# A change to a kernel

A Trainium2 kernel in raw Bass. Each change is traced through the code before it is run; then its result is given, and at the end why.

## The inputs

From the reference program:

~~~python
D_MODEL = 1024
BATCH = 1
SEQ = 512
DEPTH = 4
N_MIXERS = 3
N_A_LAYERS = (DEPTH + 2) // 3
N_B_LAYERS = (DEPTH + 1) // 3
N_C_LAYERS = DEPTH // 3
HEAD_DIM = 64
EPS = 1e-6
A_GROUPS = ((128, 1), (512, 4), (2048, 16))
A_N_GROUPS = len(A_GROUPS)
A_HEADS = 8
A_BLOCK = 128
A_IN = 3 * A_N_GROUPS * A_HEADS * HEAD_DIM
A_OUT = A_HEADS * HEAD_DIM
B_HEADS = 16
B_KV_HEADS = 4
B_IDX_HEADS = 8
B_IDX_DIM = 64
B_TOPK_MAX = 256
B_BLOCK = 128
B_SPLITS = (B_HEADS * HEAD_DIM, B_KV_HEADS * HEAD_DIM, B_KV_HEADS * HEAD_DIM,
            B_IDX_HEADS * B_IDX_DIM, B_IDX_DIM, B_IDX_HEADS)
B_IN = sum(B_SPLITS)
B_OUT = B_HEADS * HEAD_DIM
C_HEADS = 8
C_KDIM = 128
C_VDIM = 128
C_CONV = 4
C_CHUNK = 64
C_CONV_CH = 2 * C_HEADS * C_KDIM + C_HEADS * C_VDIM
C_SPLITS = (C_CONV_CH, C_HEADS * C_VDIM, C_HEADS, C_HEADS)
C_IN = sum(C_SPLITS)
C_OUT = C_HEADS * C_VDIM
D_FF = 4 * D_MODEL
NUM_BUCKETS = 32
MAX_DISTANCE = 2048
A_BIAS_COLS = A_N_GROUPS * A_HEADS
def setup_inputs(seed: int = 0) -> dict:
    key = jax.random.key(seed)
    ks = jax.random.split(key, 21)
    def nrm(k, shape, scale):
        return jax.random.normal(k, shape, jnp.float32) * scale
    def gain(k, shape):
        return 1.0 + 0.05 * jax.random.normal(k, shape, jnp.float32)
    dt = jnp.exp(jax.random.uniform(ks[20], (N_C_LAYERS, C_HEADS), jnp.float32, math.log(1e-3), math.log(1e-1)))
    return {
        'x': nrm(ks[0], (BATCH, SEQ, D_MODEL), 1.0),
        'rel_bias': nrm(ks[1], (NUM_BUCKETS, N_BIAS_COLS), 0.5),
        'norm_mix': gain(ks[2], (DEPTH, D_MODEL)),
        'norm_mlp': gain(ks[3], (DEPTH, D_MODEL)),
        'mlp_w1': nrm(ks[4], (DEPTH, D_MODEL, D_FF), D_MODEL ** -0.5),
        'mlp_w2': nrm(ks[5], (DEPTH, D_FF, D_MODEL), D_FF ** -0.5),
        'a_w_in': nrm(ks[6], (N_A_LAYERS, D_MODEL, A_IN), D_MODEL ** -0.5),
        'a_q_gain': gain(ks[7], (N_A_LAYERS, HEAD_DIM)),
        'a_k_gain': gain(ks[8], (N_A_LAYERS, HEAD_DIM)),
        'a_w_out': nrm(ks[9], (N_A_LAYERS, A_OUT, D_MODEL), A_OUT ** -0.5),
        'b_w_in': nrm(ks[10], (N_B_LAYERS, D_MODEL, B_IN), D_MODEL ** -0.5),
        'b_q_gain': gain(ks[11], (N_B_LAYERS, HEAD_DIM)),
        'b_k_gain': gain(ks[12], (N_B_LAYERS, HEAD_DIM)),
        'b_w_out': nrm(ks[13], (N_B_LAYERS, B_OUT, D_MODEL), B_OUT ** -0.5),
        'c_w_in': nrm(ks[14], (N_C_LAYERS, D_MODEL, C_IN), D_MODEL ** -0.5),
        'c_conv_w': nrm(ks[15], (N_C_LAYERS, C_CONV, C_CONV_CH), C_CONV ** -0.5),
        'c_a_log': jnp.log(jax.random.uniform(ks[16], (N_C_LAYERS, C_HEADS), jnp.float32, 1.0, 16.0)),
        'c_dt_bias': jnp.log(jnp.expm1(dt)),
        'c_o_gain': gain(ks[17], (N_C_LAYERS, C_VDIM)),
        'c_w_out': nrm(ks[18], (N_C_LAYERS, C_OUT, D_MODEL), C_OUT ** -0.5),
    }
def setup_inputs(seed=0):
    import zlib
    import numpy as np
    out = dict(_drawn_inputs(seed))
    spreads = {}
    factors = {'a_q_gain': 4.203, 'a_k_gain': 4.045, 'b_q_gain': 8.0, 'b_k_gain': 8.0, 'c_o_gain': 3.905}
    for name, (base, spread) in spreads.items():
        noise = np.random.default_rng([zlib.crc32(name.encode()), seed]).standard_normal(out[name].shape)
        drawn = base * np.exp(spread * noise) if base else spread * noise
        out[name] = __import__('jax').numpy.asarray(drawn.astype(out[name].dtype))
    for name, factor in factors.items():
        out[name] = (out[name] * factor).astype(out[name].dtype)
    return out
~~~

## The kernel

This version passes the check below. Parts that the changes do not touch are left out, as marked.

~~~python
import math
from contextlib import ExitStack
import concourse.bass as bass
import numpy as np
from concourse import mybir
F32 = mybir.dt.float32
F32R = mybir.dt.float32r
ALU = mybir.AluOpType
ACT = mybir.ActivationFunctionType
AX = mybir.AxisListType
P = 128
TOK = 512
NB = TOK // P
DM = 1024
CT = DM // P
DEPTH = 4
FF = 4 * DM
QUARTERS = FF // DM
CW = 256
EPS = 1e-6
HD = 64
A_HEADS, A_GROUPS = 8, ((128, 1), (512, 4), (2048, 16))
A_PAIRS = A_HEADS // 2
B_HEADS, B_KV, B_IDX = 16, 4, 8
TOPK = 128
C_HEADS = 8
BUCKETS = 32
BIAS_COLS = len(A_GROUPS) * A_HEADS + B_HEADS
MASKED = -1.0e30
TAKEN = -3.0e38
RW_B = TOK + P
A_NEAR, A_FAR, RW = RW_B, RW_B + 384, RW_B + 640
# ... lines 33 to 50 left out
NPARAM = G_CONV + 4 * 3 * C_HEADS
M_ID, M_ONES, M_HALVES = 0, 1, 2
M_CAUSAL, M_DECAY, M_PAST, M_LEVEL = 3, 4, 5, 6
# ... lines 54 to 59 stand in the diff
    for i in range(DEPTH):
        kind = KINDS[i]
        if kind == 0:
# ... lines 63 to 77 left out
def trunk(nc, x_in, rel_bias, params, c_gates, masks, bucket_rows, bias_mask, mlp_w1, mlp_w2,
          a_w_in, a_w_out, b_w_in, b_w_out, c_w_in, c_w_out, out, layers=range(DEPTH)):
    CHUNKS = [c for c in plan() if c[1] in layers]
# ... lines 81 to 90 left out
    def added(li, mlp):
        mixers = [CT if KINDS[i] == 2 else 2 * CT for i in layers]
        return CT * (1 + li * QUARTERS) + sum(mixers[:li + mlp])
    with ExitStack() as ctx:
        def sb(name, shape, dt=F32):
            return ctx.enter_context(nc.sbuf_tensor(name, shape, dt))
        def sem(name):
            return ctx.enter_context(nc.semaphore(name))
        x = sb("x", [P, CT, TOK])
        h_hi, h_lo = sb("h_hi", [P, CT, TOK], F32R), sb("h_lo", [P, CT, TOK], F32R)
# ... lines 101 to 104 left out
        par = sb("par", [P, NPARAM])
        com = sb("com", [P, COMMON_MASKS, P])
        halves_r = sb("halves_r", [P, P], F32R)
        eps_col, eps2_col, eps2p_col = (sb(name, [P, 1]) for name in ("eps_col", "eps2_col", "eps2p_col"))
        ident, ones, halves, causal = (com[:, k, :] for k in range(COMMON_MASKS))
        sq = [sb(f"sq{k}", [P, TOK])[:] for k in range(2)]
        ss, rs, em = (sb(name, [P, TOK])[:] for name in ("ss", "rs", "em"))
# ... lines 112 to 115 left out
        def part(n):
            a = arena[:, taken[0]:taken[0] + n]
            taken[0] += n
            assert taken[0] <= ARENA, taken[0]
            return a
# ... lines 121 to 123 left out
        relu_t = [part(TOK) for _ in range(2)]
        gsq = [part(TOK) for _ in range(2)]
        x_tok = part(NB * DM).rearrange("p (b n) -> p b n", b=NB)
        bias_rows = part(RW)
# ... lines 128 to 140 stand in the diff
        ln_done, rs_done = sem("ln_done"), sem("rs_done")
        hh_done, hl_done = sem("hh_done"), sem("hl_done")
        relu_done, gsq_done = sem("relu_done"), sem("gsq_done")
# ... lines 144 to 149 left out
        bias_mm, bias_added, bias_saved = sem("bias_mm"), sem("bias_added"), sem("bias_saved")
# ... lines 151 to 155 left out
        y_done = sem("y_done")
        yh_done, yl_done = sem("yh_done"), sem("yl_done")
        iw_turned, iw_ready = sem("iw_turned"), sem("iw_ready")
# ... lines 159 to 165 stand in the diff
        aln_done, alse_done, adelta_done = sem("aln_done"), sem("alse_done"), sem("adelta_done")
        aclamp_done, aexp_done, amix_step = sem("aclamp_done"), sem("aexp_done"), sem("amix_step")
        ay_done = sem("ay_done")
# ... lines 169 to 291 left out
        def norm_gain(m):
            return (G_MIX if m % 2 == 0 else G_MLP) + CT * layers[m // 2]
# ... lines 294 to 315 left out
        def b_masked(u):
            f, z, _ = b_unit(u)
# ... lines 318 to 324 left out
        def b_ended(i, s):
            lo, hi = b_fill(s)
# ... lines 327 to 349 left out
        def a_ended(i, G):
            lo, hi = a_share(G)
            return [x for j, x in enumerate(a_tiles(i)) if lo < 24 * j + 24 <= hi] if G >= 0 else []
# ... lines 353 to 357 left out
            return m.rearrange("p (j r) -> p r j", r=NB)
        def tanh_index(h, k):
# ... lines 360 to 365 stand in the diff
            def load(n, dst, src):
                sp.dma_start(dst, src).then_inc(raw_loaded[n % 2], 16)
            def rows(w, c0, cols, kt=CT, r0=0):
                return w[r0:r0 + kt * P, c0:c0 + cols].rearrange("(k p) n -> p k n", p=P)
            def chunk(n):
                stage, i, k, kt, _ = CHUNKS[n]
                r = raw[n % 2]
                wide = r.rearrange("p k n -> p (k n)").rearrange("p (k n) -> p k n", n=DM)
                if n >= 2:
                    sp.wait_ge(w_lo_done, n - 1)
# ... lines 376 to 385 left out
                elif stage == "bo":
                    z, c0 = k // 2, TOK * (k % 2)
                    for s in range(2):
                        r0 = (8 * z + 4 * s) * HD
                        src = b_w_out[0][r0:r0 + 4 * HD, c0:c0 + TOK].rearrange("(t p) n -> p t n", p=HD)
# ... lines 391 to 420 left out
            def mlp_chunks(i, n0, q):
                c_up = [sp.snap(q * DM + k * CW) for k in range(4)]
                r_down = c_up[0]
                free = [sp.snap(q * 8 + (n0 + k - 1)) for k in range(8)]
                for k in range(8):
                    if k < 4:
                        src = mlp_w1[i][:, bass.ds(c_up[k], CW)]
                    else:
                        src = mlp_w2[i][bass.ds(r_down, DM), (k - 4) * CW:(k - 3) * CW]
# ... lines 430 to 449 stand in the diff
                value = n + 1 if value is None else value
                pool.wait_ge(w_hi_done, value)
                s = n % 2
                for c in range(lo, hi, 2):
# ... lines 454 to 459 stand in the diff
                if m + 2 < N:
                    split(m + 2)
            def qk_scale(kind, Q, dst):
                pool.wait_ge(qrs_done, Q + 1)
                nc.gpsimd.tensor_tensor(dst, dst, mem[kind]["rs"], ALU.mult).then_inc(qk_ready, 1)
# ... lines 465 to 473 left out
                def part(G):
                    for k, n, t in a_ended(i, G - 1):
                        qk_scale(0, a_q(i, k, n, t), a_qk_tile(k, t - tile0[n]))
# ... lines 477 to 499 left out
            def mixer_b(i):
                n0, Q = first_chunk["bkw", i], q_first[i]
                def masked(u):
# ... lines 503 to 508 left out
                    nc.gpsimd.tensor_tensor(btm[t % 2][:, :, 0:n], bbias[f % 2][:, :, TOK - n:TOK],
                                            score[b].unsqueeze(1).to_broadcast([P, 2, n]), ALU.add).then_inc(tm_done, 1)
                pool.wait_ge(copied, copy_first[i] + 1)
                pool.wait_ge(rs_done, 2 * list(layers).index(i) + 1)
# ... lines 513 to 551 left out
            nc.gpsimd.memset(eps_col[:], EPS).then_inc(scaled, 1)
            nc.gpsimd.memset(eps2_col[:], EPS * EPS).then_inc(scaled, 1)
            nc.gpsimd.memset(eps2p_col[:], EPS * EPS * P).then_inc(scaled, 1)
# ... lines 555 to 574 left out
        def _(act):
            def rounding(n, raw_v=None, lin_v=None):
# ... lines 577 to 582 left out
                nc.scalar.activation(w_hi[s][:], raw[s][:], ACT.Copy).then_inc(w_hi_done, 1)
# ... lines 584 to 586 left out
            def prepare(m, c, x0):
                act.wait_ge(x_added, x0 + c + 1)
                gain = norm_gain(m) + c
                nc.scalar.activation(h_hi[:, c, :], x[:, c, :], ACT.Copy, scale=par[:, gain:gain + 1]).then_inc(hh_done, 1)
                if c >= 2 and on_pe(m):
                    act.wait_ge(sq_summed, summed_before(m) + c - 1)
# ... lines 593 to 598 stand in the diff
                if attention:
                    nc.scalar.activation(em, stat_bank[:], ACT.Identity, bias=eps2_col[:], scale=EPS / DM)
                    cols = rs_col[:, 0:2 * NB if kind == 0 else NB]
                    ins = nc.scalar.activation(cols, bank[6][:, 0:2 * NB if kind == 0 else NB], ACT.Ln,
                                               bias=eps_col[:], scale=1.0 / DM)
                if kind != 0:
                    ins = nc.scalar.activation(rs, stat_bank[:], ACT.Ln, bias=eps_col[:], scale=1.0 / DM)
                ins.then_inc(ln_done, 1)
                act.wait_ge(ln_done, m + 1)
                if attention:
                    ins = nc.scalar.activation(cols, cols, ACT.Exp, scale=-0.5)
                if kind != 0:
                    ins = nc.scalar.activation(rs, rs, ACT.Exp, scale=-0.5)
                ins.then_inc(rs_done, 1)
# ... lines 613 to 620 left out
            def hidden(j, g):
# ... lines 622 to 624 left out
                nc.scalar.activation(gsq[j % 2], relu_t[j % 2], ACT.Square).then_inc(gsq_done, 1)
                act.wait_ge(gsq_done, g[j + 1])
                nc.scalar.activation(g_hi[:, j, :], gsq[j % 2], ACT.Copy).then_inc(gh_done, 1)
            def mlp(li, i, m):
                n = first_chunk["mlp", i]
                T, G, X = tile0[n], 8 * QUARTERS * li, added(li, True)
# ... lines 631 to 643 left out
                G, X, n = G + 8 * q, X + 8 * q, n + 8 * q
# ... lines 645 to 649 left out
            def copy_tile(t, dst, src, **kw):
                act.wait_ge(lin_done, t + 1)
                nc.scalar.activation(dst, src, ACT.Copy, **kw).then_inc(copied, 1)
# ... lines 653 to 656 left out
            def qk_tile(kind, t, Q, dst, gain, query):
# ... lines 658 to 670 left out
                nc.scalar.activation(blocks(dst), src, ACT.Copy, scale=par[:, gain:gain + 1]).then_inc(q_evac, 1)
            def values(t, c, dst, far=False):
# ... lines 673 to 678 left out
                ins.then_inc(copied, 1)
            def sq_high(Q):
# ... lines 681 to 683 left out
                nc.scalar.activation(sq_parts(Q)[0], mem[0]["sq"][0], ACT.Copy).then_inc(qhi_done, 1)
            def qk_rms(kind, Q):
# ... lines 686 to 689 left out
                nc.scalar.activation(r, stat_bank[:], ACT.Ln, scale=1.0 / HD).then_inc(qln_done, 1)
                act.wait_ge(qln_done, Q + 1)
                nc.scalar.activation(r, r, ACT.Exp, scale=-0.5).then_inc(qrs_done, 1)
            def load_pair_bias(i, f):
                F = first_pair[i] + f
                if F >= 2:
                    act.wait_ge(al_done, 16 * (F - 1))
                for half in range(2):
                    for row, off, n, c in ((0, 0, 2 * P, A_NEAR), (1, 2 * P, P, A_FAR), (2, 3 * P, P, A_FAR)):
                        src = bass.AP(bias_dram.tensor, (row * A_HEADS + 2 * f + half) * RW + c, [[1, P], [1, n]])
                        nc.scalar.dma_start(abias[f % 2][:, half, off:off + n], src).then_inc(abias_loaded[f % 2], 16)
            def mixer_a(li, i):
# ... lines 702 to 710 left out
                def group_values(g):
                    n = chunk_at["av", i, 2 * g + 1]
                    for b in range(NB):
                        act.wait_ge(lin_done, tile0[n] + b // 2 + 1)
                        r = b + (NB if g else 0)
                        nc.scalar.activation(av[:, b, TOK * g:TOK * g + TOK], bank[2 + b][:], ACT.Copy,
                                             scale=rs_col[:, r:r + 1]).then_inc(copied, 1)
                def part(G):
                    for k, n, t in a_ended(i, G - 1):
                        qk_rms(0, a_q(i, k, n, t))
                    for x in a_ended(i, G):
                        qk(*x)
                        ended(*x)
                def probs(u):
                    f, c = u // A_PAIR_UNITS, 2 * (u % A_PAIR_UNITS)
                    for half in range(2):
                        act.wait_ge(al_done, 2 * (U0 + u) + half + 1)
                        t = al[u % 4][:, half, 0:P * a_blocks(u)]
                        nc.scalar.activation(t, t, ACT.Exp, bias=a_stat(f, 0)[:, c + half:c + half + 1], scale=-1.0,
                                             accum_out=a_stat(f, 1)[:, c + half:c + half + 1]).then_inc(ap_done, 1)
# ... lines 731 to 739 stand in the diff
                        qk_rms(0, Q + k - 1)
                    sq_high(Q + k)
# ... lines 742 to 747 left out
                for s in range(A_UNITS + 6):
# ... lines 749 to 755 left out
                    if 2 <= s < A_UNITS + 2 and s - 2 >= 3 * A_PAIR_UNITS:
# ... lines 757 to 759 left out
                        nc.scalar.activation(apt[u % 3], bank[4 + u % 2][:], ACT.Copy).then_inc(at_copied, 1)
                    if z == 2 and f:
                        act.wait_ge(aclamp_done, F0 + f)
                        nc.scalar.activation(asg, adl, ACT.Exp, scale=-1.0).then_inc(aexp_done, 1)
# ... lines 764 to 766 left out
                        nc.scalar.activation(asg, asg, ACT.Exp, scale=-1.0).then_inc(aexp_done, 1)
                    part(2 * s)
                    part(2 * s + 1)
                    if z == 4 and f:
                        act.wait_ge(ay_done, F0 + f)
                        nc.scalar.activation(g_hi[:, f - 1, :], o_near[(f - 1) % 2], ACT.Copy).then_inc(yh_done, 1)
                round_ahead(chunk_at["ao", i, 0])
            def mixer_b(li, i):
                n0, Q = first_chunk["bkw", i], q_first[i]
                t0 = tile0[n0]
                def load_bias(f):
                    if f >= 2:
                        act.wait_ge(l_done, 8 * (f - 1))
                    for half in range(2):
                        row = 3 * A_HEADS + 8 * (f // 4) + f % 4 + 4 * half
                        src = bass.AP(bias_dram.tensor, row * RW, [[1, P], [1, TOK]])
                        nc.scalar.dma_start(bbias[f % 2][:, half, :], src).then_inc(bbias_loaded[f % 2], 16)
                def index_relu(p):
# ... lines 785 to 788 left out
                    nc.scalar.activation(brelu[p % 6][:, 0:n], bank[2 + p % 2][:, 0:n], ACT.Relu,
                                         scale=HD ** -0.5).then_inc(idx_relu, 1)
# ... lines 791 to 868 left out
            def mixer_c(li, i):
# ... lines 870 to 913 left out
                def output_squares(h):
                    act.wait_ge(o_done, h + 1)
                    nc.scalar.activation(csq[0], bank[2][:], ACT.Square).then_inc(osq_done, 1)
                def output_norm(h):
                    act.wait_ge(osum_done, h + 1)
                    nc.scalar.activation(ors, sum_bank(h)[:], ACT.Ln, bias=eps2p_col[:], scale=1.0 / P).then_inc(oln_done, 1)
                    act.wait_ge(oln_done, h + 1)
                    nc.scalar.activation(ors, ors, ACT.Exp, scale=-0.5).then_inc(ors_done, 1)
                def high(h):
                    act.wait_ge(y32_done, h + 1)
                    nc.scalar.activation(g_hi[:, h, :], on, ACT.Copy).then_inc(yh_done, 1)
# ... lines 925 to 927 left out
                for h in range(C_HEADS):
# ... lines 929 to 938 left out
                    nc.scalar.activation(Tm, bk4(2), ACT.Copy).then_inc(t_init, 1)
                    if nxt:
                        c_tanh(i, [(h + 1, 1)])
                    for k in range(1, LEVELS):
                        act.wait_ge(w_done, 6 * h + k)
                        nc.scalar.activation(Wm, bk4(3), ACT.Copy).then_inc(w_copied, 1)
# ... lines 945 to 963 left out
                    nc.scalar.activation(wt, bk4(wt_bank(h)), ACT.Copy, scale=-1.0).then_inc(wt_copied, 1)
# ... lines 965 to 970 left out
                    if c == 1:
                        act.preload_act_table_set("natural_log_exp_and_others")
# ... lines 973 to 996 stand in the diff
                n0 = out_chunk(i)
# ... lines 998 to 1023 stand in the diff
                        if not on_pe(m):
                            sum_square(m, c - 1)
            def hidden(t, g):
                for j in range(8):
# ... lines 1028 to 1030 left out
                    nc.vector.scalar_tensor_tensor(relu_t[j % 2], lin_bank[j % 2][:], 0.0, rs, ALU.max,
                                                   ALU.mult).then_inc(relu_done, 1)
                    dve.wait_ge(gh_done, g[j + 1])
                    nc.vector.tensor_tensor(g_lo[:, j, :], gsq[j % 2], g_hi[:, j, :].bitcast(F32),
                                            ALU.subtract).then_inc(gl_done, 1)
            def mlp(li, i, m):
                T, G, X = tile0[first_chunk["mlp", i]], 8 * QUARTERS * li, added(li, True)
                dve.wait_ge(rs_done, 2 * li + 2)
                with dve.Fori(0, QUARTERS - 1) as q:
# ... lines 1040 to 1042 left out
                    for c in range(CT):
                        dve.wait_ge(lin_done, t[8 + c + 1])
                        nc.vector.tensor_tensor(x[:, c, :], x[:, c, :], lin_bank[c % 2][:], ALU.add).then_inc(x_added, 1)
# ... lines 1046 to 1049 left out
            def add_eps(kind, Q, query):
                sqs, blocks, e = mem[kind]["sq"], lambda m: m, em
                sq_ = sqs[Q % len(sqs)]
                if kind == 0:
                    what, far = query
                    blocks, e = by_block, by_class(em) if far else by_block(em)
                    if what == "query":
                        e = e[:, :, ::-1]
                elif query:
                    blocks, e = by_block, reversed_blocks(em)
                dve.wait_ge(qsq_raw, Q + 1)
                nc.vector.tensor_tensor(blocks(sq_), blocks(sq_), e, ALU.add).then_inc(qsq_done, 1)
            def sq_low(Q):
                hi, lo = sq_parts(Q)
                dve.wait_ge(qhi_done, opening[Q] + 1)
                nc.vector.tensor_tensor(lo, mem[0]["sq"][0], hi.bitcast(F32), ALU.subtract).then_inc(qlo_done, 1)
# ... lines 1066 to 1117 left out
                def part(G):
                    for k, n, t in a_ended(i, G):
                        add_eps(0, a_q(i, k, n, t), ("query" if t == tile0[n] else "key", k % 3 > 0))
# ... lines 1121 to 1310 left out
            def mixer_c(li, i):
# ... lines 1312 to 1366 left out
                for h in range(C_HEADS):
# ... lines 1368 to 1374 left out
                    ins.then_inc(age_done, 1)
# ... lines 1376 to 1430 left out
                for c in range(NB - 1):
                    state_step(LAST, c)
                    if c == 0:
# ... lines 1434 to 1465 stand in the diff
                s, j = n % 2, t - tile0[n]
                b = lin_bank[t % 2]
                a_hi, a_lo = acts
                steps = []
                if tok is None or tok == "quad":
                    cols = slice(P * j, P * j + P)
                    first = 0 if tok is None else kt * (CHUNKS[n][2] // 2)
                    for c in range(kt):
                        for w, a in ((w_hi, a_hi), (w_hi, a_lo), (w_lo, a_hi)):
                            if tok == "quad":
                                lhsT = w[s][:].rearrange("p k n -> p (k n)")[:, TOK * c + P * j:TOK * c + P * j + P]
                            else:
                                lhsT = w[s][:, c, cols]
                            steps.append((b[:], lhsT, a[:, first + c, :], first + c, len(steps) == 0,
                                          len(steps) == 3 * kt - 1))
                else:
                    for tb in (2 * j, 2 * j + 1):
                        for c in range(kt):
                            for z, (w, a) in enumerate(((w_hi, a_hi), (w_hi, a_lo), (w_lo, a_hi))):
                                lhsT = a[:, c, P * tb:P * tb + P]
# ... lines 1486 to 1492 stand in the diff
                for k in range(lo, hi):
# ... lines 1494 to 1499 stand in the diff
            H = (h_hi, h_lo)
            def norm(m, columns=False):
                pe.wait_ge(ss_added, ss_before(m) + 7)
                mm = nc.tensor.matmul(stat_bank[:], ones, ss, start=True, stop=True)
                if columns:
                    for b in range(2 * NB if columns == "classes" else NB):
                        cols = ss[:, P * b:P * b + P] if b < NB else by_class(ss)[:, b - NB, :]
                        mm = nc.tensor.matmul(bank[6][:, b:b + 1], cols, ones[:, 0:1], start=True, stop=True)
                mm.then_inc(norm_sum, 1)
            def out_ahead(i, j, lo, hi):
# ... lines 1510 to 1513 left out
            def square_sum(m, c):
                pe.wait_ge(sq_done, 8 * m + c + 1)
                mm = nc.tensor.matmul(stat_bank[:], ones, sq[c % 2], start=c == 0, stop=c == CT - 1)
                mm.then_inc(sq_summed if c < CT - 1 else norm_sum, 1)
            def joined(i, j, pairs, lo, hi):
# ... lines 1519 to 1521 left out
                if lo == 0:
                    pe.wait_ge(w_lo_done, n0 + 1)
                    pe.wait_ge(*evac[t - 2])
                for k in range(lo, hi):
                    f, z = pairs[k // 3], k % 3
                    if f >= 2 and z == 0:
                        pe.wait_ge(w_lo_done, n0 + 2)
# ... lines 1529 to 1536 left out
            def out_proj(li, i):
# ... lines 1538 to 1551 left out
                for k in range(4):
                    for j in range(2):
                        lo = 24 * (kt - 1) // kt if k == 0 else 0
                        product(n0 + k, tile0[n0 + k] + j, (g_hi, g_lo), kt, lo, 24, yl_done, y_first[i], None)
            def mlp_quarter(n, v_h, v_lo, v_x, v_relu, v_g, beside=None):
                for k in range(8):
                    s = (n + k) % 2
                    for j in range(2):
                        t = 2 * k + j
                        if j == 0:
                            pe.wait_ge(w_lo_done, v_lo[k])
                        if t < 2:
                            pe.wait_ge(x_added, v_x[t - 1])
                        elif t < 10:
                            pe.wait_ge(relu_done, v_relu[t - 1])
                        else:
                            pe.wait_ge(x_added, v_x[t - 9])
                        a_hi, a_lo = (h_hi, h_lo) if k < 4 else (g_hi, g_lo)
                        for c in range(CT):
                            if k == 0 and j == 0:
                                pe.wait_ge(hl_done, v_h + c + 1)
                            if k == 4 and j == 0:
                                pe.wait_ge(gl_done, v_g[c + 1])
                            for z, (w, a) in enumerate(((w_hi, a_hi), (w_hi, a_lo), (w_lo, a_hi))):
# ... lines 1576 to 1600 stand in the diff
                if Q:
                    pe.wait_ge(qln_done, Q)
                if spread[0]:
                    pe.wait_ge(aclamp_done, spread[0])
                summed[0] = Q + 1
                if Q in opening:
                    hi, lo = sq_parts(Q)
                    nc.tensor.matmul(stat_bank[:], halves_r[:], hi, start=True, stop=False)
                    nc.tensor.matmul(stat_bank[:], halves_r[:], lo, start=False, stop=True).then_inc(ssq_done, 1)
                    return
                sqs = mem[kind]["sq"]
                nc.tensor.matmul(stat_bank[:], halves, sqs[Q % len(sqs)], start=True, stop=True).then_inc(ssq_done, 1)
            def mixer_a(li, i):
# ... lines 1614 to 1620 stand in the diff
                            sum_qk(0, Q + 5)
                        pe.wait_ge(w_lo_done, n + 1)
                        s = n % 2
                        quads = [w[s][:].rearrange("p k n -> p (k n)").rearrange("p (k n) -> p k n", n=TOK)
                                 for w in (w_hi, w_lo)]
                        for b in range(NB):
                            if g and half == 0:
                                pe.wait_ge(copied, copy_first[i] + 4 * (g - 1) + b + 1)
                            for c in range(4):
                                for z, (w, a) in enumerate(((0, h_hi), (0, h_lo), (1, h_hi))):
# ... lines 1631 to 1636 left out
                def fill(G):
                    lo, hi = a_share(G)
# ... lines 1639 to 1644 left out
                def scores(u):
# ... lines 1646 to 1660 left out
                    else:
                        cols = slice(P * (z - NB), P * (z - NB) + P)
# ... lines 1663 to 1696 left out
                def difference(f):
# ... lines 1698 to 1700 left out
                    for z in range(A_PAIR_UNITS):
                        for half in range(2):
# ... lines 1703 to 1705 left out
                            mm = nc.tensor.matmul(out, lse[:, c:c + 1].to_broadcast([P, HD]), ident[:, ::-1], start=z == 0,
                                                  stop=z == A_PAIR_UNITS - 1)
                    mm.then_inc(adelta_done, 1)
                    spread[0] = F0 + f + 1
                for k in range(6):
                    n = chunk_at["aqk", i, k // 2]
# ... lines 1712 to 1720 stand in the diff
                for s in range(A_UNITS + 4):
                    f, z = divmod(s, A_PAIR_UNITS)
                    if 3 <= s < A_UNITS + 3:
# ... lines 1724 to 1730 left out
                    for j, lo, hi in A_EARLY.get(s, ()):
                        joined(i, j, (0, 1, 2), lo, hi)
# ... lines 1733 to 1836 left out
            def mixer_c(li, i):
# ... lines 1838 to 2008 left out
                for c in range(NB):
                    if c:
                        from_state(LAST, c)
                    if c < 3:
                        fill(C_HEADS, 15 + c, 16 + c)
# ... lines 2014 to 2046 stand in the diff
    part = np.log(d / np.float32(exact)) / np.float32(math.log(2048 / exact)) * np.float32(BUCKETS - exact)
    large = np.minimum(exact + part.astype(np.int32), BUCKETS - 1)
    return np.where(dist < exact, dist, large)
def constants():
    r, c = np.arange(P)[:, None], np.arange(P)[None, :]
    masks = np.zeros((NMASK, P, P), np.float32)
    masks[M_ID] = r == c
    masks[M_ONES] = 1.0
    masks[M_HALVES] = r // HD == c // HD
    masks[M_CAUSAL] = np.where(c > P - 1 - r, MASKED, 0.0)
    masks[M_DECAY] = np.where(r > c, MASKED, 0.0)
    masks[M_PAST] = r <= c
# ... lines 2059 to 2075 left out
def layout(inputs):
    masks, bucket_rows, bias_mask = constants()
    params = np.concatenate([
# ... lines 2079 to 2102 left out
~~~

## The check

Each version is built for the chip and then run in the instruction-level simulator with its race detector on. The run must end, and the outputs must be finite and agree with the reference within bounds. A version can fail by a data race, a semaphore race, a deadlock, NaN or inf, wrong values, a read of memory that it has not written, or a refusal by the build. The simulator fills memory that was never written with NaN and refuses most reads of bytes that still belong to an earlier tile.

## Change 1, to the kernel above

~~~diff
--- before.py
+++ after.py
@@ -54,6 +54,7 @@
 LEVELS = 7
 NMASK = M_LEVEL + LEVELS
 COMMON_MASKS = 4
+OUT_PARTS = ((0, 4), (4, 6), (6, 8))
 KINDS = (0, 1, 2, 0)
 def plan():
     chunks = []
@@ -128,13 +129,16 @@
         rb_in = part(BIAS_COLS)
         bucket_sb = part(RW)
         bmask_sb = part(RW)
+        first_sq = relu_t + gsq + [part(TOK) for _ in range(4)]
         bank = [ctx.enter_context(nc.psum_tensor(f"bank{k}", [P, TOK], F32)) for k in range(8)]
         lin_bank = bank[0:2]
         stat_bank = bank[7]
         bias_dram = nc.dram_tensor("bias_scratch", [BIAS_COLS, RW], F32, kind="Internal").ap()
         raw_loaded = [sem(f"raw_loaded{s}") for s in range(2)]
         w_hi_done, w_lo_done, lin_done = sem("w_hi_done"), sem("w_lo_done"), sem("lin_done")
-        const_loaded, x_loaded = sem("const_loaded"), sem("x_loaded")
+        par_loaded, com_loaded, bias_in_loaded = sem("par_loaded"), sem("com_loaded"), sem("bias_in_loaded")
+        x_loaded = [sem(f"x_loaded{s}") for s in range(2)]
+        w_lo_first = sem("w_lo_first")
         x_turned, x_added = sem("x_turned"), sem("x_added")
         sq_done, ss_added, norm_sum = sem("sq_done"), sem("ss_added"), sem("norm_sum")
         sq_summed = sem("sq_summed")
@@ -159,7 +163,8 @@
         idx_done, idx_relu, idx_acc = sem("idx_done"), sem("idx_relu"), sem("idx_acc")
         topk_step, mask_ready, tm_done = sem("topk_step"), sem("mask_ready"), sem("tm_done")
         scaled = sem("scaled")
-        out_turned, out_copied, out_saved = sem("out_turned"), sem("out_copied"), sem("out_saved")
+        out_turned, out_copied = sem("out_turned"), [sem(f"out_copied{e}") for e in range(2)]
+        out_saved = sem("out_saved")
         as_done, al_done, ap_done, ar_done = sem("as_done"), sem("al_done"), sem("ap_done"), sem("ar_done")
         an_done, at_turned, at_copied = sem("an_done"), sem("at_turned"), sem("at_copied")
         apv_done, ao_done = sem("apv_done"), sem("ao_done")
@@ -360,6 +365,15 @@
             if k == 3:
                 return min(4 * h + 9, 24 + h)
             return k + (3 * h if h < 2 else 4 * h - 2)
+        def out_bank(k, b):
+            return bank[2 + b] if k == 0 else bank[(6, 7, 2, 3)[b]]
+        def copy_out(engine, e, k, b, a, z):
+            engine.wait_ge(out_turned, k + 1)
+            src, dst = out_bank(k, b)[:, P * (a % 4):P * (a % 4 + z - a)], x_tok[:, b, P * a:P * z]
+            if e:
+                nc.scalar.activation(dst, src, ACT.Copy).then_inc(out_copied[e], 1)
+            else:
+                nc.vector.tensor_copy(dst, src).then_inc(out_copied[e], 1)
         block = ctx.enter_context(nc.Block())
         @block.sync
         def _(sp):
@@ -430,20 +444,30 @@
                     src = src.rearrange("(k p) n -> p k n", p=P)
                     sp.wait_ge(w_lo_done, free[k])
                     load(n0 + k, raw[(n0 + k) % 2][:], src)
-            sp.dma_start(com[:], masks[0:COMMON_MASKS * P, :].rearrange("(k p) n -> p k n", p=P)).then_inc(const_loaded, 16)
-            for b in range(NB):
-                sp.dma_start(x_tok[:, b, :], x_in[b * P:(b + 1) * P, :]).then_inc(x_loaded, 16)
+            sp.dma_start(com[:, 0, :], masks[0:P, :]).then_inc(x_loaded[0], 16)
+            for s in range(2):
+                cols = slice(TOK * s, TOK * s + TOK)
+                sp.dma_start(x_tok[:, :, cols], x_in[:, cols].rearrange("(b p) n -> p b n", p=P)).then_inc(x_loaded[s], 16)
             for i in layers:
                 n = min(first_chunk[s, j] for s, j in first_chunk if j == i)
                 n_mlp = first_chunk["mlp", i]
                 for k in range(n, n_mlp):
+                    if k == 1:
+                        rest = masks[P:COMMON_MASKS * P, :].rearrange("(k p) n -> p k n", p=P)
+                        sp.dma_start(com[:, 1:, :], rest).then_inc(com_loaded, 16)
+                    if k == 2:
+                        sp.dma_start(bucket_sb[0:BUCKETS, :], bucket_rows).then_inc(bias_in_loaded, 16)
+                        sp.dma_start(rb_in[0:BUCKETS, :], rel_bias).then_inc(bias_in_loaded, 16)
+                        sp.dma_start(bmask_sb[0:BIAS_COLS, :], bias_mask).then_inc(bias_in_loaded, 16)
                     chunk(k)
                 with sp.Fori(0, QUARTERS) as q:
                     mlp_chunks(i, n_mlp, q)
-            for b in range(NB):
-                sp.wait_ge(out_copied, 2 * b + 2)
-                sp.dma_start(out[b * P:(b + 1) * P, :], x_tok[:, b, :]).then_inc(out_saved, 16)
-            sp.wait_ge(out_saved, 16 * NB)
+            blocks = out.rearrange("(b p) n -> p b n", p=P)
+            for k, (a, z) in enumerate(OUT_PARTS):
+                for e in range(2):
+                    sp.wait_ge(out_copied[e], 2 * k + 2)
+                    sp.dma_start(blocks[:, e::2, a * P:z * P], x_tok[:, e::2, a * P:z * P]).then_inc(out_saved, 16)
+            sp.wait_ge(out_saved, 32 * len(OUT_PARTS))
         @block.gpsimd
         def _(pool):
             def split(n, value=None, lo=0, hi=CT):
@@ -454,6 +478,8 @@
                     k = slice(c, c + 2)
                     ins = nc.gpsimd.tensor_tensor(w_lo[s][:, k, :], raw[s][:, k, :], w_hi[s][:, k, :].bitcast(F32),
                                                   ALU.subtract)
+                    if n == 0 and c + 2 < CT:
+                        ins.then_inc(w_lo_first, 1)
                 if hi == CT:
                     ins.then_inc(w_lo_done, 1)
             def split_ahead(m):
@@ -593,6 +619,12 @@
                 elif c >= 2:
                     act.wait_ge(ss_added, ss_before(m) + max(1, c - 2))
                 nc.scalar.activation(sq[c % 2], x[:, c, :], ACT.Square).then_inc(sq_done, 1)
+            def high_x(c):
+                act.wait_ge(x_added, c + 1)
+                gain = norm_gain(0) + c
+                nc.scalar.activation(h_hi[:, c, :], x[:, c, :], ACT.Copy, scale=par[:, gain:gain + 1]).then_inc(hh_done, 1)
+            def square_x(c):
+                nc.scalar.activation(first_sq[c], x[:, c, :], ACT.Square).then_inc(sq_done, 1)
             def norm(m, kind):
                 act.wait_ge(norm_sum, m + 1)
                 attention = kind in (0, 1)
@@ -731,9 +763,16 @@
                 def logs(f):
                     act.wait_ge(ap_done, 2 * (U0 + 8 * f + 8))
                     nc.scalar.activation(a_stat(f, 3), a_stat(f, 1), ACT.Ln).then_inc(aln_done, 1)
-                load_pair_bias(i, 0)
+                if li:
+                    load_pair_bias(i, 0)
+                else:
+                    act.wait_ge(bias_added, 1)
+                    nc.scalar.dma_start(bias_dram, bias_rows[0:BIAS_COLS, :]).then_inc(bias_saved, 16)
                 act.wait_ge(rs_done, 2 * li + 1)
                 for k in range(6):
+                    if li == 0 and k == 2:
+                        act.wait_ge(bias_saved, 16)
+                        load_pair_bias(i, 0)
                     n = chunk_at["aqk", i, k // 2]
                     qk(k // 2, n, tile0[n] + k % 2)
                     if k:
@@ -973,24 +1012,23 @@
                 output_squares(LAST)
                 output_norm(LAST)
                 high(LAST)
-            act.dma_start(par[:], params).then_inc(const_loaded, 16)
-            act.dma_start(bucket_sb[0:BUCKETS, :], bucket_rows).then_inc(const_loaded, 16)
-            act.dma_start(rb_in[0:BUCKETS, :], rel_bias).then_inc(const_loaded, 16)
-            act.dma_start(bmask_sb[0:BIAS_COLS, :], bias_mask).then_inc(const_loaded, 16)
+            act.dma_start(par[:], params).then_inc(par_loaded, 16)
             act.preload_act_table_set("natural_log_exp_and_others")
-            act.wait_ge(const_loaded, 80)
-            nc.scalar.activation(halves_r[:], halves, ACT.Copy)
+            act.wait_ge(par_loaded, 16)
             nc.scalar.activation(par[:, G_AQ:G_AQ + 2], par[:, G_AQ:G_AQ + 2], ACT.Copy, scale=-HD ** -0.5).then_inc(scaled, 1)
             nc.scalar.activation(par[:, G_BQ:G_BQ + 1], par[:, G_BQ:G_BQ + 1], ACT.Copy, scale=-HD ** -0.5).then_inc(scaled, 1)
             nc.scalar.activation(par[:, G_CONV:NPARAM], par[:, G_CONV:NPARAM], ACT.Copy, scale=0.5).then_inc(scaled, 1)
             act.wait_ge(scaled, 6)
-            act.wait_ge(bias_added, 1)
-            nc.scalar.dma_start(bias_dram, bias_rows[0:BIAS_COLS, :]).then_inc(bias_saved, 16)
             for c in range(CT):
-                prepare(0, c, 0)
+                high_x(c)
+                if 1 <= c <= 3:
+                    square_x(c - 1)
                 if c in (3, 7):
                     rounding(c // 4)
-            act.wait_ge(bias_saved, 16)
+            for c in range(3, CT):
+                square_x(c)
+            act.wait_ge(com_loaded, 16)
+            nc.scalar.activation(halves_r[:], halves, ACT.Copy).then_inc(scaled, 1)
             for li, i in enumerate(layers):
                 norm(2 * li, KINDS[i])
                 (mixer_a, mixer_b, mixer_c)[KINDS[i]](li, i)
@@ -998,26 +1036,35 @@
                 residual(n0, added(li, True) - CT, 2 * li + 1)
                 norm(2 * li + 1, None)
                 mlp(li, i, 2 * li + 2 if li + 1 < len(layers) else None)
+            for k, (a, z) in enumerate(OUT_PARTS):
+                for b in (1, 3):
+                    copy_out(act, 1, k, b, a, z)
         @block.vector
         def _(dve):
-            def sum_square(m, c):
+            def sum_square(m, c, squares=None):
                 if c == 0:
                     return
+                squares = [sq[k % 2] for k in range(CT)] if squares is None else squares
                 dve.wait_ge(sq_done, 8 * m + c + 1)
                 if c >= 2:
                     dve.wait_ge(ss_added, ss_before(m) + c - 1)
-                nc.vector.tensor_tensor(ss, sq[0] if c == 1 else ss, sq[c % 2], ALU.add).then_inc(ss_added, 1)
+                nc.vector.tensor_tensor(ss, squares[0] if c == 1 else ss, squares[c], ALU.add).then_inc(ss_added, 1)
             def low_x(m, c):
                 gain = norm_gain(m) + c
                 dve.wait_ge(hh_done, 8 * m + c + 1)
                 nc.vector.scalar_tensor_tensor(h_lo[:, c, :], x[:, c, :], par[:, gain:gain + 1],
                                                h_hi[:, c, :].bitcast(F32), ALU.mult, ALU.subtract).then_inc(hl_done, 1)
+            def copies_out(k):
+                for b in (0, 2):
+                    copy_out(dve, 0, k, b, *OUT_PARTS[k])
             def residual(t0, x0, m):
                 for c in range(CT + 1):
                     if c < CT:
                         dve.wait_ge(lin_done, t0 + c + 1)
                         nc.vector.tensor_tensor(x[:, c, :], x[:, c, :], lin_bank[(t0 + c) % 2][:],
                                                 ALU.add).then_inc(x_added, 1)
+                    if m is None and c in (5, 6):
+                        copies_out(c - 5)
                     if m is not None and c:
                         dve.wait_ge(x_added, x0 + c)
                         low_x(m, c - 1)
@@ -1434,32 +1481,28 @@
                         silu(LAST, 3)
                 output(LAST)
                 low(LAST)
+            for c in range(CT + 2):
+                if c < CT:
+                    dve.wait_ge(x_turned, c + 1)
+                    nc.vector.tensor_copy(x[:, c, :], bank[2 + c % 4][:]).then_inc(x_added, 1)
+                if c >= 2:
+                    dve.wait_ge(x_added, c - 1)
+                    low_x(0, c - 2)
+            for c in range(1, CT):
+                sum_square(0, c, first_sq)
+            dve.wait_ge(bias_in_loaded, 48)
             dve.wait_ge(bias_mm, 1)
             for k in range(3):
                 a, z = TOK * k, min(RW, TOK * k + TOK)
-                ins = nc.vector.tensor_tensor(bias_rows[0:BIAS_COLS, a:z], bank[(2, 3, 6)[k]][0:BIAS_COLS, 0:z - a],
+                ins = nc.vector.tensor_tensor(bias_rows[0:BIAS_COLS, a:z], bank[2 + k][0:BIAS_COLS, 0:z - a],
                                               bmask_sb[0:BIAS_COLS, a:z], ALU.add)
             ins.then_inc(bias_added, 1)
-            for c in range(CT):
-                dve.wait_ge(x_turned, c + 1)
-                nc.vector.tensor_copy(x[:, c, :], bank[4 + c % 2][:]).then_inc(x_added, 1)
-                if c:
-                    dve.wait_ge(x_added, c)
-                    low_x(0, c - 1)
-                    sum_square(0, c - 1)
-            dve.wait_ge(x_added, CT)
-            low_x(0, CT - 1)
-            sum_square(0, CT - 1)
             for li, i in enumerate(layers):
                 (mixer_a, mixer_b, mixer_c)[KINDS[i]](li, i)
                 n0 = out_chunk(i)
                 residual(tile0[n0], added(li, True) - CT, 2 * li + 1)
                 mlp(li, i, 2 * li + 2 if li + 1 < len(layers) else None)
-            for b in range(NB):
-                for half in range(2):
-                    k = 2 * b + half
-                    dve.wait_ge(out_turned, k + 1)
-                    nc.vector.tensor_copy(x_tok[:, b, half * 512:half * 512 + 512], bank[4 + k % 2][:]).then_inc(out_copied, 1)
+            copies_out(2)
         @block.tensor
         def _(pe):
             def product(n, t, acts, kt, lo, hi, act_sem, act0, tok):
@@ -1486,7 +1529,7 @@
                                 steps.append((b[:, CW * (tb % 2):CW * (tb % 2) + CW], lhsT,
                                               w[s][:, c, :], c, c + z == 0, c == kt - 1 and z == 2))
                 lo, hi = lo * len(steps) // 24, hi * len(steps) // 24
-                if lo == 0:
+                if lo == 0 and t > 0:
                     pe.wait_ge(w_lo_done, n + 1)
                     if t >= 2 and evac[t - 2][0] is not None:
                         pe.wait_ge(*evac[t - 2])
@@ -1494,6 +1537,8 @@
                     o, lhsT, rhs, c, start, stop = steps[k]
                     if act_sem is not None and (k == 0 or steps[k - 1][3] < c) :
                         pe.wait_ge(act_sem, act0 + c + 1)
+                    if t == 0 and k % 6 == 0:
+                        pe.wait_ge(w_lo_first, c // 2 + 1) if c < CT - 2 else pe.wait_ge(w_lo_done, 1)
                     mm = nc.tensor.matmul(o, lhsT, rhs, start=start, stop=stop)
                 if hi == len(steps):
                     mm.then_inc(lin_done, 2 if CHUNKS[n][0] == "cab" else 1)
@@ -1576,25 +1621,60 @@
                                 mm = nc.tensor.matmul(lin_bank[j][:], w[s][:, c, P * j:P * j + P], a[:, c, :],
                                                       start=c + z == 0, stop=c == CT - 1 and z == 2)
                         mm.then_inc(lin_done, 1)
-                        if t == 0 and beside is not None:
-                            beside()
+                        if beside is not None:
+                            beside(t)
             def mlp_norm(li, i):
                 if KINDS[i] == 0:
                     square_sum(2 * li + 1, CT - 2)
                     square_sum(2 * li + 1, CT - 1)
                 else:
                     norm(2 * li + 1)
+            def turn_out(c):
+                for b in range(NB):
+                    mm = nc.tensor.transpose(out_bank(c // 4, b)[:, P * (c % 4):P * (c % 4) + P],
+                                             x[:, c, P * b:P * b + P], ident)
+                if c + 1 in [z for _, z in OUT_PARTS]:
+                    mm.then_inc(out_turned, 1)
+            def out_beside(t):
+                X = added(len(layers), False) - CT
+                if t == 12:
+                    pe.wait_ge(x_added, X + 3)
+                    for c in range(3):
+                        turn_out(c)
+                if t == 13:
+                    pe.wait_ge(x_added, X + 4)
+                    turn_out(3)
+                if t == 14:
+                    pe.wait_ge(out_copied[0], 2)
+                    pe.wait_ge(out_copied[1], 2)
+                    pe.wait_ge(x_added, X + 6)
+                    turn_out(4)
+                    turn_out(5)
+                if t == 15:
+                    pe.wait_ge(out_copied[0], 4)
+                    pe.wait_ge(out_copied[1], 4)
+                    for c in (6, 7):
+                        pe.wait_ge(x_added, X + c + 1)
+                        turn_out(c)
             def mlp(li, i):
                 n = first_chunk["mlp", i]
                 G, X = 8 * QUARTERS * li, added(li, True)
                 v_g = {k: G + k for k in range(1, 9)}
+                def norm_beside(t):
+                    if t == 0:
+                        mlp_norm(li, i)
                 mlp_quarter(n, 8 * (2 * li + 1), [n + k + 1 for k in range(8)], {k: X + k for k in range(-1, 7)}, v_g, v_g,
-                            lambda: mlp_norm(li, i))
-                with pe.Fori(1, QUARTERS) as q:
+                            norm_beside)
+                looped = QUARTERS - (li + 1 == len(layers))
+                with pe.Fori(1, looped) as q:
                     v_lo = [pe.snap(q * 8 + (n + k + 1)) for k in range(8)]
                     v_x = {k: pe.snap(q * 8 + (X + k)) for k in range(-1, 7)}
                     v_g = {k: pe.snap(q * 8 + (G + k)) for k in range(1, 9)}
                     mlp_quarter(n, 8 * (2 * li + 1), v_lo, v_x, v_g, v_g)
+                for q in range(looped, QUARTERS):
+                    v_g = {k: q * 8 + G + k for k in range(1, 9)}
+                    mlp_quarter(n, 8 * (2 * li + 1), [q * 8 + n + k + 1 for k in range(8)],
+                                {k: q * 8 + X + k for k in range(-1, 7)}, v_g, v_g, out_beside)
             spread, summed = [0], [0]
             def sum_qk(kind, Q):
                 pe.wait_ge(qlo_done, opening[Q] + 1) if Q in opening else pe.wait_ge(qsq_done, Q + 1)
@@ -1614,7 +1694,17 @@
                 U0, F0, Q, Y = first_a[i], first_pair[i], q_first[i], y_first[i]
                 def tile(n, t, lo, hi, act_sem=None):
                     product(n, t, H, CT, lo, hi, act_sem, 16 * li, None)
+                def bias_table():
+                    pe.wait_ge(bias_in_loaded, 48)
+                    pe.wait_ge(x_added, CT)
+                    for k in range(3):
+                        a, z = TOK * k, min(RW, TOK * k + TOK)
+                        mm = nc.tensor.matmul(bank[2 + k][0:BIAS_COLS, 0:z - a], rb_in[0:BUCKETS, :],
+                                              bucket_sb[0:BUCKETS, a:z], start=True, stop=True)
+                    mm.then_inc(bias_mm, 1)
                 def values(g):
+                    if g == 0 and li == 0:
+                        pe.wait_ge(bias_added, 1)
                     for half in range(2):
                         n = chunk_at["av", i, 2 * g + half]
                         if g == 0 and half == 1:
@@ -1712,9 +1802,15 @@
                     t = tile0[n] + k % 2
                     if k == 0:
                         tile(n, t, 0, 24, hl_done)
-                        norm(2 * li, "classes")
+                        if li:
+                            norm(2 * li, "classes")
                         continue
                     tile(n, t, 0, 24)
+                    if li == 0 and k == 1:
+                        bias_table()
+                        pe.wait_ge(com_loaded, 16)
+                        norm(0, "classes")
+                        pe.wait_ge(scaled, 7)
                     sum_qk(0, Q + k - 1)
                 for g in range(3):
                     values(g)
@@ -2014,33 +2110,19 @@
                     to_state(LAST, c)
                 output_sum(LAST)
                 fill(C_HEADS, 18, 21)
-            pe.wait_ge(const_loaded, 80)
-            for k in range(3):
-                a, z = TOK * k, min(RW, TOK * k + TOK)
-                mm = nc.tensor.matmul(bank[(2, 3, 6)[k]][0:BIAS_COLS, 0:z - a], rb_in[0:BUCKETS, :], bucket_sb[0:BUCKETS, a:z],
-                                      start=True, stop=True)
-            mm.then_inc(bias_mm, 1)
-            pe.wait_ge(x_loaded, 16 * NB)
             for c in range(CT):
-                if c >= 2:
-                    pe.wait_ge(x_added, c - 1)
+                if c == 0:
+                    pe.wait_ge(x_loaded[0], 32)
+                if c >= 4:
+                    pe.wait_ge(x_loaded[1], 16)
+                    pe.wait_ge(x_added, c - 3)
                 for b in range(NB):
-                    mm = nc.tensor.transpose(bank[4 + c % 2][:, P * b:P * b + P], x_tok[:, b, P * c:P * c + P], ident)
+                    mm = nc.tensor.transpose(bank[2 + c % 4][:, P * b:P * b + P], x_tok[:, b, P * c:P * c + P], ident)
                 mm.then_inc(x_turned, 1)
             for li, i in enumerate(layers):
                 (mixer_a, mixer_b, mixer_c)[KINDS[i]](li, i)
                 out_proj(li, i)
                 mlp(li, i)
-            pe.wait_ge(x_added, added(len(layers), False))
-            for b in range(NB):
-                for half in range(2):
-                    k = 2 * b + half
-                    if k >= 2:
-                        pe.wait_ge(out_copied, k - 1)
-                    for c in range(4):
-                        mm = nc.tensor.transpose(bank[4 + k % 2][:, P * c:P * c + P],
-                                                 x[:, 4 * half + c, P * b:P * b + P], ident)
-                    mm.then_inc(out_turned, 1)
 def t5_bucket(dist):
     exact = BUCKETS // 2
     d = np.maximum(dist, 1).astype(np.float32)
~~~

### Trace

1. Hunks in order.
- `OUT_PARTS` names three column ranges: (0,4), (4,6), (6,8).
- `first_sq` is `relu_t + gsq` plus four new arena parts. `const_loaded` becomes `par_loaded`, `com_loaded` and `bias_in_loaded`; `x_loaded` becomes a pair; `w_lo_first` is new; `out_copied` becomes a pair.
- `out_bank` and `copy_out` are new.
- sync: split loads, bias loads before chunk 2, six output DMAs.
- gpsimd: `w_lo_first` increments.
- scalar: `high_x`, `square_x`, bias save inside `mixer_a`, late `halves_r`, output copies.
- vector: x copies first, sums next, bias add last; `copies_out` inside `residual`.
- tensor: first tile waits per pair, `beside(t)`, last quarter unrolled, `bias_table`, norm moved to k=1, transposes over banks 2 to 5.

2. Initial loads. `x_loaded[0]` receives 16 from `com[:, 0, :]` and 16 from the left columns; PE waits for 32, the full sum of both, so a mixture of partial completions cannot meet it. `x_loaded[1]` has one DMA and a wait of 16. `bias_in_loaded` has three DMAs and waits of 48. `com_loaded` has one. sync issues `rest` before chunk 1 and the bias inputs before chunk 2, whose `w_lo_done` wait therefore does not stand in front of them.

3. Transposes. c=0..3 fill banks 2,3,4,5. c=4 reuses bank 2 and waits `x_added` 1, the copy of c=0; c=7 reuses bank 5 and waits 4. Correct. Vector: trip c=0 and 1 only copy; c=2 copies, then `low_x(0)` with `x_added` 1 and `hh_done` 1; c=9 does `low_x(7)` after `x_added` 8. Scalar `high_x(c)` waits `x_added` c+1, which vector produces before it asks for `hh_done` c-1. No cycle.

4. Squares. `square_x` runs 0,1,2 at c=1,2,3, then 3..7, so `sq_done` counts 1..8 in column order. Eight distinct buffers remove the reuse waits that `prepare` held. x[c] was already waited for by `high_x`. `sum_square(0, c, first_sq)` for c=1 waits `sq_done` 2 and reads buffers 0 and 1; c=7 waits 8. `ss_added` ends at 7, as PE's norm asks. Later writers of `relu_t` and `gsq` come after the norm.

5. Could other engines read `par` or `com` too early? Vector reads `par` after `hh_done`, which follows `par_loaded`. PE reads only `ident` until `com_loaded` 16, waited just before `norm(0, "classes")`. `halves_r` is written after scalar's `com_loaded` wait and signals `scaled` 7; PE waits 7 before `sum_qk`. Scalar's own wait for 6 precedes that seventh increment: three gpsimd memsets and three scalings.

6. First product. For t=0, 24 steps, three per c. Waits stand at k=0,6,12,18: c=0,2,4 ask `w_lo_first` 1,2,3; c=6 asks `w_lo_done` 1. `split(0)` increments at c=0,2,4 and ends with `w_lo_done`. Each pair's w_lo increment follows the `w_hi_done` wait, so w_hi is covered. t=1 still takes the `w_lo_done` wait through `t > 0`.

7. Bias table. PE after tile 1 waits `bias_in_loaded` 48 and `x_added` 8, so banks 2,3,4 are drained. RW is 1280: slices 512, 512, 256, each within one bank. Vector adds from the same `bank[2 + k]` after `bias_mm`. `values(0)` overwrites banks 2 to 5 and waits `bias_added` 1. Norm uses banks 7 and 6, disjoint from the reads. Does PE stall on scalar? Tile 2 needs the evacuation of tile 0, but norm is already issued. Scalar's norm needs `norm_sum` 1; next `bias_added`, which vector reaches after its sums; next `rs_done`. Closed with no cycle.

8. Scalar then starts the DMA from `bias_rows` to DRAM and runs qk k=0 and 1 before `bias_saved` 16. Could those q outputs, or vector's and gpsimd's work on them, land on `bias_rows` in the arena? The mixer's arena map is in left-out lines, so that question stays open. At k=2 the wait comes before `load_pair_bias`, so the DRAM read is ordered after the DRAM write, as the Trainium skill's DMA page demands for dependent DMAs (a wait on the first one's semaphore). Later `bias_dram` reads are also issued from scalar.

9. Last quarter. For li=3, `looped` is 3; the loop takes q=1,2 and the unrolled trip is q=3. `added(4, False) - 8` equals `added(3, True) + 24`, that is X+8q for q=3, so the waits name the final sums. t=12 asks for 3 adds (tiles 8..10); t=13 for 4; t=14 for 6 (tile 13); t=15 for 7 and 8. All those tiles are issued by then. Earlier layers keep `looped` 4 and never use `out_beside`.

10. Cross waits there. Vector at c=5 adds tile 13, then `copies_out(0)` waits `out_turned` 1, given at t=13 after only X+4. PE at t=14 needs `out_copied[0]` 2 and `[1]` 2; scalar's copies follow its rounding of the last chunk, which tile 14 had already needed. Turning 4 and 5 needs X+6, reached by add c=5 before the copies. Vector adds c=6 from tile 14, issued before the beside, then copies part 1 on `out_turned` 2. PE at t=15 needs 4 and 4, both reachable. Vector adds c=7, PE turns 6 and 7, `copies_out(2)` ends. No circle.

11. Bank conflicts at the output. Part 0 is in banks 2..5: vector reads 2,4; scalar 3,5. Parts 1 and 2 are in 6,7,2,3: vector 6,2; scalar 7,3. The PSUM page forbids two engines in one bank and quadrant at once. Part 1 writes into 2,3 follow the part 0 copies; part 2 writes follow the part 1 copies by the counts of 4. Products use banks 0 and 1. `stat_bank` (7) was last read by scalar's norm before the hidden tiles. Columns: a=4,z=6 gives 0..256; a=6,z=8 gives 256..512, matching `P * (c % 4)`.

12. Stores. For each k and e the wait is 2k+2, two copies per part per engine; b 0,2 go with e=0 and 1,3 with e=1, matching `e::2`. Six DMAs give 96, equal to `32 * 3`. `x_tok` is apart from `relu_t` and `gsq`, so writing it while the MLP still runs is safe among the printed names.

13. Space. The four parts add 2048 words per partition, guarded by `assert taken[0] <= ARENA`; the total is not printed. The semaphore count grows by five.

14. Weighing. Every printed wait and bank pairing agrees. The riskiest new access is the part 1 transposes into banks 2 and 3, closed by `pe.wait_ge(out_copied[0], 2)` and `pe.wait_ge(out_copied[1], 2)`. The remaining doubt is the arena placement of `bias_rows` against the first two q tiles, which would be a data race. The forecast is a pass.

Verdict before the run: it passes the check (chance of passing: 80 in 100).

### Result

The version passed the check.

## Why change 1 passed

A near version failed with a data race:

~~~text
PsumBankConflict: PSUM bank conflict (core 0): PE WRITE(bank6) and the earlier DVE READ(bank6) both use PSUM bank 6, partitions 0-31, and nothing orders them: the earlier instruction is DVE instruction #1882 and engine PE is only synchronized with DVE instructions through #1881.
Prior Instruction I-8515 : DVE TensorCopy wait:S[out_turned]>=2 out=[dt.float32@arena_set+2560:[[20840, 128], [1, 256]]] in=[dt.float32@bank6_set:[[512, 128], [1, 256]]]  update:S[out_copied0]++1
[cut]
~~~

From that version to this one:

~~~diff
--- before.py
+++ after.py
@@ -1652,4 +1652,6 @@
                     turn_out(5)
                 if t == 15:
+                    pe.wait_ge(out_copied[0], 4)
+                    pe.wait_ge(out_copied[1], 4)
                     for c in (6, 7):
                         pe.wait_ge(x_added, X + c + 1)
~~~

The tightest place is the last turn of the output. Parts 1 and 2 share banks: `out_bank` gives `(6, 7, 2, 3)[b]` for both, part 1 in columns 0 to 256 and part 2 in 256 to 512. `turn_out(6)` therefore writes banks that vector and scalar may still be reading for part 1. The columns are disjoint, but the PSUM page forbids two engines in one bank and quadrant at the same time, and the message applies the same rule.

At `t == 15` the lines `pe.wait_ge(out_copied[0], 4)` and `pe.wait_ge(out_copied[1], 4)` hold PE until both engines have made four copies.

The near version lacks exactly these two lines. In the `t == 15` branch its only wait before `turn_out(6)` is `x_added` at X+7. Vector makes that add at c=6, just before `copies_out(1)`, so it orders nothing about the part 1 copies. The message fits: DVE `TensorCopy` #1882 waits `out_turned` >= 2, reads 256 columns of bank 6 and increments `out_copied0`, while PE is synchronized only through #1881. The writer is likely a transpose of `turn_out(6)`. Scalar's reads of banks 7 and 3 likely lost their ordering too (not run).

On a chip. No chip run of this version is shown, and a pass in the simulator leaves that open.

The trace in hindsight. The forecast was right. Steps 10 and 11 decide it: PE at `t == 15` needs 4 and 4, and "part 2 writes follow the part 1 copies by the counts of 4". Step 14 instead names the part 1 transposes into banks 2 and 3, held by the counts of 2, as riskiest; that is a real guard, but the near run broke at the counts of 4. Step 8 left the place of `bias_rows` in the arena open, and step 13 the arena total; the pass settles both for this build and simulator. Step 10 rests partly on left-out scalar lines for the rounding order, and on the unprinted call of `residual` with `m` None.

To carry over. When output transposes are overlapped with the additions that feed them and PSUM banks are reused by column halves, check for every reuse that PE waits on each reader's copy count. A wait on the input's add counter covers nothing that engine does after the add.
